# A change to a kernel

A Trainium2 kernel in raw Bass. Each change is traced through the code before it is run; then its result is given, and at the end why.

## The inputs

From the reference program:

~~~python
D_MODEL = 1024
BATCH = 1
SEQ = 1024
DEPTH = 2
DEC_BATCH = 8
DEC_SEQ = 8
PAST_LEN = 1024
PAGE_SIZE = 128
HEAD_DIM = 64
N_HEADS_A = 8
N_HEADS_B = 4
DIL_PAIRS = ((128, 1), (512, 4), (2048, 16))
WIN_MAX = 2048
Q_BLOCK = 128
ROPE_THETA = 500000.0
ROPE_DIM = HEAD_DIM // 4
A_W = N_HEADS_A * HEAD_DIM
B_W = N_HEADS_B * 2 * HEAD_DIM
D_IN = 3 * A_W + 3 * B_W
D_MIX = A_W + B_W
SPLITS = [A_W, 2 * A_W, 3 * A_W, 3 * A_W + B_W, 3 * A_W + 2 * B_W]
POOL_WINDOWS = (2, 4, 8, 16)
POOL_MAX = 16
POOL_STATE = POOL_MAX - 1
POOL_GROUP = D_MODEL // len(POOL_WINDOWS)
D_FF = -(-8 * D_MODEL // (3 * 256)) * 256
N_AB_LAYERS = (DEPTH + 1) // 2
N_POOL_LAYERS = DEPTH // 2
RMS_EPS = 1e-6
SUBLN_EPS = 1e-5
NEG = -1e30
kernel_name = 'hybrid_dilated_diff_pool_decoder_step'
_drawn_inputs = setup_inputs
def setup_inputs(seed: int = 0) -> dict:
    key = jax.random.key(seed)
    ks = jax.random.split(key, 24)
    f32 = jnp.float32
    n_pages = PAST_LEN // PAGE_SIZE
    n_phys = (5 * DEC_BATCH * n_pages + 3) // 4
    win = min(WIN_MAX, PAST_LEN)
    def nrm(k, shape, scale=1.0):
        return jax.random.normal(k, shape, f32) * scale
    perm = jax.random.permutation(ks[7], n_phys)[: DEC_BATCH * n_pages]
    page_table = perm.reshape(DEC_BATCH, n_pages).astype(jnp.int32)
    return {
        'x_prompt': nrm(ks[0], (BATCH, SEQ, D_MODEL)),
        'x_sample': nrm(ks[1], (DEC_BATCH, DEC_SEQ, D_MODEL)),
        'cache_k_b': nrm(ks[2], (N_AB_LAYERS, n_phys, PAGE_SIZE, N_HEADS_B, 2 * HEAD_DIM)),
        'cache_v_b': nrm(ks[3], (N_AB_LAYERS, n_phys, PAGE_SIZE, N_HEADS_B, 2 * HEAD_DIM)),
        'cache_win_k_a': nrm(ks[4], (N_AB_LAYERS, DEC_BATCH, win, N_HEADS_A, HEAD_DIM)),
        'cache_win_v_a': nrm(ks[5], (N_AB_LAYERS, DEC_BATCH, win, N_HEADS_A, HEAD_DIM)),
        'state_pool': nrm(ks[6], (N_POOL_LAYERS, DEC_BATCH, POOL_STATE, D_MODEL)),
        'page_table': page_table,
        'ln_mix': 1.0 + nrm(ks[8], (DEPTH, D_MODEL), 0.05),
        'ln_ffn': 1.0 + nrm(ks[9], (DEPTH, D_MODEL), 0.05),
        'ln_final': 1.0 + nrm(ks[10], (D_MODEL,), 0.05),
        'w_in': nrm(ks[11], (N_AB_LAYERS, D_MODEL, D_IN), D_MODEL ** -0.5),
        'w_out': nrm(ks[12], (N_AB_LAYERS, D_MIX, D_MODEL), D_MIX ** -0.5),
        'lambda_q1': nrm(ks[13], (N_AB_LAYERS, HEAD_DIM), 0.1),
        'lambda_k1': nrm(ks[14], (N_AB_LAYERS, HEAD_DIM), 0.1),
        'lambda_q2': nrm(ks[15], (N_AB_LAYERS, HEAD_DIM), 0.1),
        'lambda_k2': nrm(ks[16], (N_AB_LAYERS, HEAD_DIM), 0.1),
        'subln_g': 1.0 + nrm(ks[17], (N_AB_LAYERS, 2 * HEAD_DIM), 0.05),
        'pool_w': nrm(ks[18], (N_POOL_LAYERS, len(POOL_WINDOWS), POOL_GROUP, POOL_GROUP), POOL_GROUP ** -0.5),
        'pool_scale': 0.5 + nrm(ks[19], (N_POOL_LAYERS, D_MODEL), 0.05),
        'w_gate': nrm(ks[20], (DEPTH, D_MODEL, D_FF), D_MODEL ** -0.5),
        'w_up': nrm(ks[21], (DEPTH, D_MODEL, D_FF), D_MODEL ** -0.5),
        'w_down': nrm(ks[22], (DEPTH, D_FF, D_MODEL), D_FF ** -0.5),
    }
def setup_inputs(seed=0):
    import zlib
    import numpy as np
    out = dict(_drawn_inputs(seed))
    spreads = {}
    factors = {}
    for name, (base, spread) in spreads.items():
        noise = np.random.default_rng([zlib.crc32(name.encode()), seed]).standard_normal(out[name].shape)
        drawn = base * np.exp(spread * noise) if base else spread * noise
        out[name] = jnp.asarray(drawn.astype(out[name].dtype))
    for name, factor in factors.items():
        out[name] = (out[name] * factor).astype(out[name].dtype)
    return out
~~~

## The kernel

This version passes the check below. Parts that the changes do not touch are left out, as marked.

~~~python
from contextlib import ExitStack
import numpy as np
import concourse.bass as bass
from concourse import mybir
F32 = mybir.dt.float32
F32R = mybir.dt.float32r
I32 = mybir.dt.int32
ALU = mybir.AluOpType
ACT = mybir.ActivationFunctionType
AX = mybir.AxisListType
P = 128
D = 1024
KD = D // P
S = 1024
DB, T = 8, 8
NS = DB * T
# ... lines 17 to 20 left out
CH = ((0, 384), (384, 384), (768, 320))
NC = len(CH)
CW = 384
PAST = 1024
# ... lines 25 to 70 left out
    main, head, before, state, rows = [], [], [], [], []
# ... lines 72 to 81 left out
def build_step(nc, d):
    st = ExitStack()
    with st:
# ... lines 85 to 91 left out
        ident = persistent("ident", [P, P])
        ones = persistent("ones", [P, P])
        gains = persistent("gains", [P, 49])
        small = persistent("small", [P, 24])
# ... lines 96 to 120 left out
        toks = placed("toks", rest + 88064, [NS, 6, 512])
# ... lines 122 to 131 left out
        qblk = placed("qblk", q + 34816, [P, 2, DB, 4, 32])
        qcur = placed("qcur", q + 43008, [P, 2, 4, 32])
        knT = placed("knT", q + 44032, [P, 2, 4, NS])
        dmask = placed("dmask", q + 46080, [P, 2, PAST + NS])
        dnew = placed("dnew", q + 54784, [P, 2, 120])
        comb = placed("comb", q + 55744, [P, 3, 32])
# ... lines 138 to 166 left out
        ps = st.enter_context(nc.psum_tensor("ps", [P, 8, 512], F32))
        qs_dram = nc.dram_tensor("q_rows", [2, S, 512], F32, kind="Internal").ap()
        def sem(name):
            return st.enter_context(nc.semaphore(name))
        consts = d["consts"]
        def const(name, rows=P):
            o, n = OFF[name]
            return consts[0:rows, o:o + n]
# ... lines 175 to 206 left out
        proj_done = sem("proj_done")
        proj_rows = sem("proj_rows")
        rotary_products = sem("rotary_products")
        rows_rotated = sem("rows_rotated")
# ... lines 211 to 222 left out
        dec_tables_loaded = sem("dec_tables_loaded")
# ... lines 224 to 227 left out
        dec_q_zeroed = sem("dec_q_zeroed")
        dec_qk_turned = sem("dec_qk_turned")
        dec_qk_ready = sem("dec_qk_ready")
        dec_k_turned = sem("dec_k_turned")
        dec_k_odd = sem("dec_k_odd")
        dec_k_even = sem("dec_k_even")
        dec_q_current = sem("dec_q_current")
# ... lines 235 to 238 left out
        dec_recip = sem("dec_recip")
        dec_weights = sem("dec_weights")
        dec_p_turned = sem("dec_p_turned")
        dec_p_ready = sem("dec_p_ready")
        dec_values_done = sem("dec_values_done")
        dec_rows_out = sem("dec_rows_out")
# ... lines 245 to 250 stand in the diff
        v_loaded = [sem(f"v_loaded{i}") for i in range(2)]
        qk_ready = [sem("q_ready"), sem("k_ready")]
        scores_done = sem("scores_done")
        scores_masked = sem("scores_masked")
        exps_ready = sem("exps_ready")
        second_recip = sem("second_recip")
# ... lines 257 to 304 left out
        def unit_src(kind, layer, b):
            if kind == "out":
                return d["w_out"][0].rearrange("(k p) n -> p k n", p=P)[:, :, b * 256:(b + 1) * 256]
            if kind == "gate":
                return d["w_gate"][layer].rearrange("(k p) n -> p k n", p=P)[:, :, bass.ts(b, 256)]
            if kind == "up":
                return d["w_up"][layer].rearrange("(k p) n -> p k n", p=P)[:, :, bass.ts(b, 256)]
# ... lines 312 to 331 left out
        def gate_up_part(n, first):
            return (n % 2, n // 2) if first else divmod(n, NC)
# ... lines 334 to 407 left out
        def prompt_dve(dve):
            tt, ts, stt = dve.tensor_tensor, dve.tensor_scalar, dve.scalar_tensor_tensor
            def masked(u):
# ... lines 411 to 414 left out
                for s in range(2):
                    bank = score_bank(i, s)
                    dve.memset(small[:, 12 + 2 * (u % 2) + s:13 + 2 * (u % 2) + s], 0.0)
                    dve.tensor_tensor_reduce(sm[:, u % 4, s, 0:n], ps[:, bank:bank + 1 + i // 4].rearrange("p a n -> p (a n)")[:, 0:n],
                                             pmask[:, mix, S - n:S], 1.0, 3.0e38, ALU.add, ALU.min, pstat[:, u % 4, s, 0:1]).then_inc(scores_masked, 1)
            def weights(u):
                pair, mix, i, n = unit_at(u)
                for s in range(2):
                    st_ = pstat[:, u % 4, s]
                    dve.wait_ge(exps_ready, 2 * u + s + 1)
                    if mix and s:
                        dve.reciprocal(st_[:, 1:2], st_[:, 2:3]).then_inc(second_recip, 1)
                        dve.wait_ge(second_recip, u - 31)
                        ts(st_[:, 3:4], st_[:, 1:2], small[:, 6:7], None, ALU.mult).then_inc(weight_ready, 1)
                    else:
                        dve.reciprocal(st_[:, 3:4], st_[:, 2:3]).then_inc(weight_ready, 1)
            def combine(u):
                pair, mix, i, n = unit_at(u)
                if mix:
                    dve.wait_ge(weight_ready, 2 * u + 2)
                    dve.wait_ge(probs_ready, 64 + u - 31)
                    first = sm[:, u % 4, 0, 0:n]
                    stt(first, sm[:, u % 4, 1, 0:n], pstat[:, u % 4, 1, 3:4], first, ALU.mult, ALU.add).then_inc(probs_combined, 1)
# ... lines 438 to 479 left out
        def unit_high(act, n, slot, dst):
            act.wait_ge(unit_loaded[slot], raw_count(n, slot))
            act.activation(dst[:, 0], raw_of(n, slot), ACT.Copy).then_inc(unit_hi, 1)
        def unit_low(dve, n, slot, dst):
            dve.wait_ge(unit_hi, n + 1)
            dve.tensor_tensor(dst[:, 1], raw_of(n, slot), dst[:, 0].bitcast(F32), ALU.subtract).then_inc(unit_lo, 1)
# ... lines 486 to 488 left out
        def head_scale(dve, w):
            _, _, src, _ = head_chunk(w)
            dve.wait_ge(head_spread, w + 1)
            dve.scalar_tensor_tensor(src, src, small[:, 7:8], ps[:, spread_bank(w)], ALU.mult, ALU.mult).then_inc(head_scaled, 1)
# ... lines 493 to 504 left out
        def head_sums(pe, w):
            src, ready = squares_of(w)
            pe.wait_ge(head_squares_ready, ready)
            for t in range(4):
                q_ = pe.matmul(ps[:, 0, 4 * w + t:4 * w + t + 1], src[:, t * P:(t + 1) * P], ones[:, 0:1], start=True, stop=True)
            if w % 4 == 3:
                q_.then_inc(head_squares_summed, 1)
        def head_broadcast(pe, w):
# ... lines 513 to 517 left out
            for t in range(4):
                q_ = pe.matmul(ps[:, spread_bank(w), t * P:(t + 1) * P], ones[:], diag[:, 4 * (w % 2) + t], start=True, stop=True)
            q_.then_inc(head_spread, 1)
        def prompt_act(act):
# ... lines 522 to 541 left out
            def out(pair, g):
# ... lines 543 to 546 left out
                dst = ob[:, j, g * 512:(g + 1) * 512] if mix else xn[:, j, 0, g * 512:(g + 1) * 512]
                act.activation(dst, ps[:, 6 + g], ACT.Copy).then_inc(outputs_hi, 1)
# ... lines 549 to 570 left out
            act.activation(srms[:], ps[:, 3, 0:256], ACT.Sqrt, bias=small[:, 9:10], scale=1.0 / P).then_inc(sample_root, 1)
# ... lines 572 to 578 left out
        def prompt_pe(pe):
# ... lines 580 to 583 left out
            def turn_qk(pair, r):
# ... lines 585 to 589 left out
                for i in range(4):
                    q_ = pe.transpose(ps[:, 4 + t % 2, i * P:(i + 1) * P], qkv[:, pair % 2, part, 4 * half + i], ident[:])
                q_.then_inc(probs_turned, 1)
            def score_pieces(u):
                return [(c0, s) for c0 in range(0, unit_at(u)[3], 512) for s in range(2)]
            def scores(u, pieces):
# ... lines 596 to 604 left out
                for c0, s in pieces:
                    w = min(512, n - c0)
                    rows = head_rows(s)
                    q_ = mm(ps[:, score_bank(i, s) + c0 // 512, 0:w], qk[rows, pair % 2, 0, i * P:(i + 1) * P],
                            qk[rows, pair % 2, 1, c0:c0 + w], start=True, stop=True)
                if pieces[-1] == score_pieces(u)[-1]:
                    q_.then_inc(scores_done, 1)
            def turn_p(u, groups):
# ... lines 613 to 615 left out
                for s, k0, cnt in groups:
# ... lines 617 to 620 left out
                    for k in range(k0, k0 + cnt):
                        q_ = pe.transpose(ps[:, 4 + t % 2, (k - k0) * P:(k - k0 + 1) * P], sm[:, u % 4, s, k * P:(k + 1) * P], ident[:])
                    q_.then_inc(probs_turned, 1)
            def values(u):
# ... lines 625 to 635 left out
                for kt in range(i + 1):
                    for s in range(1 if mix else 2):
                        rows = slice(0, P) if mix else head_rows(s)
                        q_ = mm(ps[rows, 6 + g, (i % 4) * P:(i % 4 + 1) * P], qkv[:, pair % 2, 2, kt, rows], pT[:, u % 2, s, kt],
                                start=(kt == 0), stop=(kt == i))
                q_.then_inc(values_done, 1)
            for r in range(4):
                turn_qk(0, r)
            for step in range(UNITS + VALUE_LAG):
# ... lines 645 to 650 left out
                if 0 <= step - TURN_LAG < UNITS:
                    u = step - TURN_LAG
                    groups = turn_groups(u)
                    first = 1 if unit_at(u)[1] else 2
                    turn_p(u, groups[:first])
                    scores(step, pieces[2:])
                    if groups[first:]:
                        turn_p(u, groups[first:])
# ... lines 659 to 663 left out
                    pe.wait_ge(sample_squares_ready, 1)
                    pe.matmul(ps[:, 3, 0:256], ones[:], ssq[:], start=True, stop=True).then_inc(sample_squares_summed, 1)
                    head_sums(pe, 3)
                if step >= UNITS + 2:
                    head_broadcast(pe, step - UNITS - 2)
                if 0 <= step - VALUE_LAG < UNITS:
                    values(step - VALUE_LAG)
# ... lines 671 to 677 stand in the diff
        def _(sp):
            w_in = d["w_in"][0].rearrange("(k p) n -> p k n", p=P)
            def input_load(i):
                n = input_rows(i)
                if i >= 4:
                    sp.wait_ge(input_transposed, i - 3)
# ... lines 684 to 692 left out
            sp.dma_start(ident[:], const("ident")).then_inc(ident_loaded, 16)
# ... lines 694 to 699 left out
            sp.dma_start(cs[:], const("cs").rearrange("p (i c) -> p i c", i=9)).then_inc(rotary_loaded, 16)
# ... lines 701 to 711 left out
            def load_pages(pages, raw, name, s):
                for j, page in enumerate(pages):
                    sp.dma_start(raw[1][:, j], d[name][0, bass.ds(page, 1)].rearrange("a p h n -> p (a h n)")).then_inc(s[1], 16)
            def page_numbers(b):
                return [sp.value_load(ptab[0:1, bass.ds(b * NPAGE + j, 1)], min_val=0, max_val=NPHYS - 1) for j in range(NPAGE)]
            sp.dma_start(ptab[:], d["page_table"].rearrange("b n -> (b n)").rearrange("(a n) -> a n", a=1)).then_inc(page_table_loaded, 16)
            sp.wait_ge(proj_done, 45)
            load_window(0, kraw, "cache_win_k_a", dec_k_loaded)
# ... lines 720 to 730 stand in the diff
            sp.reg_mov(turned, 8)
            sp.reg_mov(used, 0)
            sp.wait_ge(dec_k_turned, 8)
            load_window(1, kraw, "cache_win_k_a", dec_k_loaded)
            with sp.Fori(0, DB - 2) as b:
                pages = page_numbers(b + 1)
# ... lines 737 to 760 left out
            for pair in range(8):
# ... lines 762 to 770 left out
                if pair == 0:
                    for m, name in enumerate(("maskA", "maskB")):
                        sp.dma_start(pmask[:, m], const(name)).then_inc(mask_loaded, 16)
# ... lines 774 to 810 left out
            for i in range(9):
                n = P if i < 8 else NS
                sp.wait_ge(out_rows_ready, i + 1)
                dst = d["o_y_p"][0, i * P:(i + 1) * P] if i < 8 else d["o_y_s"].rearrange("b t n -> (b t) n")
                sp.dma_start(dst, yrow[0:n, i % 3]).then_inc(out_stored[i % 3], 16)
# ... lines 816 to 818 left out
        def _(pool):
            for g in range(6):
                rot = ROPE0.get(g)
                for i in range(8):
                    t = g * 8 + i
                    if rot is None:
                        pool.wait_ge(proj_rows, g * 9 + i + 1)
                    else:
                        pool.wait_ge(rows_rotated, rot + i + 1)
                    dst = (qs_dram[g // 3, i * P:(i + 1) * P] if g % 3 == 0 else
# ... lines 829 to 834 stand in the diff
                    pool.wait_ge(rows_rotated, rot + 9)
                if g in (4, 5):
                    dst = d["o_kb_s" if g == 4 else "o_vb_s"][0].rearrange("b t h n -> (b t) (h n)")
                    pool.dma_start(dst, toks[:, g]).then_inc(sample_rows_stored, 16)
                if g in (1, 2):
                    dst = d["o_wk_s" if g == 1 else "o_wv_s"][0].rearrange("b t h n -> b t (h n)")
                    for b in range(DB):
                        pool.dma_start(dst[b, PAST - T:PAST], toks[b * T:(b + 1) * T, g]).then_inc(sample_rows_stored, 16)
            pool.wait_ge(sample_rows_stored, 16 * (2 + 2 * DB))
            def move_window(b):
                for src, dst in (("cache_win_k_a", "o_wk_s"), ("cache_win_v_a", "o_wv_s")):
                    a, o = (d[n][0, bass.ds(b, 1)].rearrange("a t h n -> (a t) (h n)") for n in (src, dst))
                    pool.dma_start(o[0:PAST - T], a[T:PAST]).then_inc(windows_moved, 16)
            for u in range(UNITS):
# ... lines 849 to 852 left out
                for s in range(1 if mix else 2):
                    pool.wait_ge(weight_ready, 2 * u + s + 1)
                    buf = sm[:, u % 4, s, 0:n]
                    pool.tensor_tensor(buf, buf, pstat[:, u % 4, s, 3:4].to_broadcast([P, n]), ALU.mult).then_inc(probs_ready, 1)
            for w in range(8):
# ... lines 858 to 860 left out
                for t in range(4):
                    r = pool.tensor_tensor(diag[:, 4 * (w % 2) + t], ident[:],
                                           obstat[:, 1, 4 * w + t:4 * w + t + 1].to_broadcast([P, P]), ALU.mult)
                r.then_inc(head_diags, 1)
            pool.wait_ge(windows_moved, 32 * DB)
            pool.dma_start(d["o_pl_s"][0][:, 0:STATE - T], d["state_pool"][0][:, T:STATE]).then_inc(state_stored, 16)
            pool.wait_ge(bands_loaded, 32)
            for i in range(9):
                rows = Y(i).rearrange("p (k n) -> p k n", n=P)
                n = P if i < 8 else NS
                pool.wait_ge(rows_scaled, i + 1)
                pool.tensor_tensor(rows, rows, pool_gain()[0:n], ALU.mult).then_inc(rows_ready, 1)
            pool.wait_ge(rows_ready, 9)
            pool.dma_start(d["o_pl_p"][0, 0], Y(7)[P - STATE:P]).then_inc(state_stored, 16)
            for b in range(DB):
                pool.dma_start(d["o_pl_s"][0, b, STATE - T:STATE], Y(8)[b * T:(b + 1) * T]).then_inc(state_stored, 16)
            pool.wait_ge(state_stored, 160)
        @block.scalar
        def _(act):
            def input_square(i):
# ... lines 881 to 886 left out
                act.activation(xstat[0:n, i, 1:2], xstat[0:n, i, 0:1], ACT.Sqrt, bias=small[0:n, 8:9], scale=1.0 / D).then_inc(input_rooted, 1)
# ... lines 888 to 895 left out
            def proj_hi(m):
                g, half = divmod(m, 2)
                act.wait_ge(proj_w_loaded[m % 2], 16 * (m // 2 + 1))
                if g >= 2:
                    act.wait_ge(proj_done, 9 * (g - 1))
                act.activation(wp[:, g % 2, 0, 4 * half:4 * half + 4], wpraw[:, m % 2], ACT.Copy).then_inc(proj_w_hi, 1)
            def proj_out(m):
                g, i = divmod(m, 9)
                act.wait_ge(proj_done, m + 1)
                if i < 8:
# ... lines 906 to 908 left out
                    act.activation(tok[:, t % 3], ps[:, proj_bank(m)], ACT.Copy).then_inc(proj_rows, 1)
                else:
                    act.activation(toks[:, g], ps[0:NS, proj_bank(m)], ACT.Copy).then_inc(proj_rows, 1)
# ... lines 912 to 925 left out
            act.activation(small[0:1, 2:4], small[0:1, 0:2], ACT.Exp).then_inc(lambda_exps, 1)
# ... lines 927 to 937 left out
            def dec_evac(tr):
                for j in range(0, 8, 2):
                    act.wait_ge(dec_k_turned, tr + j + 1)
                    act.activation(dkT[:, :, j * P:(j + 1) * P], TK(j), ACT.Copy).then_inc(dec_k_even, 1)
            def out_rows(dd):
                act.wait_ge(dec_values_done, dd + 1)
# ... lines 944 to 948 left out
            def dec_act(b, m, last=False):
                dd = b * 2 + m
                first = isinstance(dd, int) and dd == 0
                act.wait_ge(dec_negmax, dd + 1)
# ... lines 953 to 956 left out
                if not last:
                    act.wait_ge(dec_scores_done, dd + 1)
# ... lines 959 to 997 left out
            def hidden(layer, b, par):
                g0 = b * GU_PER + FFN_G[layer]
                first = isinstance(b, int) and b == 0
                act.wait_ge(group_done, FFN_A[layer] if first else b * ADD_PER + (FFN_A[layer] - ADD_PER))
# ... lines 1002 to 1120 left out
            for i in range(9):
                n = P if i < 8 else NS
# ... lines 1123 to 1125 left out
                act.activation(ystat[0:n, i, 1:2], ystat[0:n, i, 0:1], ACT.Sqrt, bias=small[0:n, 8:9],
                               scale=1.0 / D).then_inc(out_roots, 1)
        @block.vector
        def _(dve):
            tt, ts, stt = dve.tensor_tensor, dve.tensor_scalar, dve.scalar_tensor_tensor
            dve.memset(ones[:], 1.0).then_inc(fills_done, 1)
            dve.memset(small[:, 8:9], 1e-6).then_inc(fills_done, 1)
            dve.memset(small[:, 9:10], 1e-5).then_inc(fills_done, 1)
            def input_scale(i):
# ... lines 1135 to 1138 left out
                stt(xrow[0:n, i % 2], xin[0:n, i % 4], xstat[0:n, i, 2:3], first_gain[0:n], ALU.mult, ALU.mult).then_inc(input_scaled, 1)
# ... lines 1140 to 1149 left out
            def rotate(g, i):
                n = P if i < 8 else NS
                rows = tok[:, (g * 8 + i) % 3] if i < 8 else toks[:, g]
# ... lines 1153 to 1156 left out
                dve.wait_ge(proj_rows, g * 9 + i + 1)
                tt(co, r16, cs[0:n, i:i + 1, 0:16].to_broadcast([n, 8, 16]), ALU.mult).then_inc(rotary_products, 1)
                tt(si, r16, cs[0:n, i:i + 1, 16:32].to_broadcast([n, 8, 16]), ALU.mult).then_inc(rotary_products, 1)
                dve.wait_ge(rotary_products, 2 * c + 2)
                tt(r16[:, :, 0:8], co[:, :, 0:8], si[:, :, 8:16], ALU.subtract)
                tt(r16[:, :, 8:16], co[:, :, 8:16], si[:, :, 0:8], ALU.add).then_inc(rows_rotated, 1)
# ... lines 1163 to 1175 left out
            for j in range(2):
                dve.tensor_tensor_reduce(lamtmp[:, j], lamrow[:, 2 * j], lamrow[:, 2 * j + 1], 1.0, 0.0, ALU.mult, ALU.add,
                                         small[0:1, j:j + 1]).then_inc(lambda_dots, 1)
# ... lines 1179 to 1183 left out
            tt(small[0:1, 10:11], small[0:1, 2:3], small[0:1, 3:4], ALU.subtract).then_inc(small_ready, 1)
            dve.wait_ge(small_ready, 1)
            ts(small[0:1, 4:5], small[0:1, 10:11], LAM0, None, ALU.add).then_inc(small_ready, 1)
# ... lines 1187 to 1189 left out
            dve.tensor_copy(small[:, 5:6], ps[:, 2, 0:1]).then_inc(small_ready, 1)
            ts(small[:, 6:7], ps[:, 2, 0:1], -1.0, None, ALU.mult).then_inc(small_ready, 1)
            dve.wait_ge(gains_ready, 1)
            ts(small[:, 7:8], gains[:, 48:49], 1.0 - LAM0, None, ALU.mult).then_inc(small_ready, 1)
            dve.wait_ge(small_ready, 5)
            rotate(0, 8)
            proj_lo(4)
            proj_lo(5)
            for g in range(1, 6):
                for i in range(9 if g in ROPE0 else 0):
                    rotate(g, i)
# ... lines 1201 to 1223 stand in the diff
                    dve.tensor_copy(dkT[:, :, j * P:(j + 1) * P], TK(j)).then_inc(dec_k_odd, 1)
# ... lines 1225 to 1231 stand in the diff
                dve.wait_ge(dec_masked, dd + 1)
                ts(dstat[:, m, 1:2], dstat[:, m, 0:1], -0.125, None, ALU.mult).then_inc(dec_negmax, 1)
                if not final:
                    next_q(b + 1, m)
                if not (final and m):
                    dec_evac(dd * 8 + 8)
                dve.wait_ge(dec_exps, dd + 1)
                dve.reciprocal(dstat[:, m, 3:4], dstat[:, m, 2:3]).then_inc(dec_recip, 1)
                dve.wait_ge(dec_recip, dd + 1)
                mix_w = (dmix[:, 1, 0:32], comb[:, 2]) if m else (dmix[:, 0], comb[:, 0:2].rearrange("p a n -> p (a n)"))
                ts(*mix_w, dstat[:, m, 3:4], None, ALU.mult).then_inc(dec_weights, 1)
# ... lines 1243 to 1251 stand in the diff
            dec_dve(DB - 1, 0, True)
            dec_dve(DB - 1, 1, True)
            prompt_dve(dve)
            dve.wait_ge(attn_hi, 1)
            tt(xn[:, 0:4, 1, S:NT], osam[:, 0], xn[:, 0:4, 0, S:NT].bitcast(F32), ALU.subtract).then_inc(attn_lo, 1)
            for w in range(5):
# ... lines 1258 to 1261 left out
            def lo(n, slot, dst):
                unit_low(dve, n, slot, dst)
            def chunk_fold(r, c, k):
# ... lines 1265 to 1270 left out
                tt(sums[:, c0:c0 + cn], sums[:, c0:c0 + cn], sq_[:, fold % 2, 0:cn], ALU.add).then_inc(squares_added, 1)
# ... lines 1272 to 1276 left out
            def chunk_piece(r, f):
# ... lines 1278 to 1284 left out
                stt(pieces[:, f % 4, 0:cn], x[:, k, c0:c0 + cn], gains[:, GAIN[r] + k:GAIN[r] + k + 1], sums[:, c0:c0 + cn],
                    ALU.mult, ALU.mult).then_inc(norm_pieces, 1)
# ... lines 1287 to 1305 left out
            stt(samples, samples, small[:, 7:8], srms[:], ALU.mult, ALU.mult).then_inc(sample_scaled, 1)
# ... lines 1307 to 1309 left out
            def add(a, idx, k, c, scale=None):
                c0, cn = CH[c]
                dst = x[:, k, c0:c0 + cn]
                dve.wait_ge(group_done, a + 1)
                if scale is None:
                    tt(dst, ps[:, 4 + idx % 4, 0:cn], dst, ALU.add).then_inc(group_added, 1)
                else:
                    stt(dst, ps[:, 4 + idx % 4, 0:cn], scale, dst, ALU.mult, ALU.add).then_inc(group_added, 1)
            def hidden(layer, b, par):
                g0 = b * GU_PER + FFN_G[layer]
                first = isinstance(b, int) and b == 0
                for n in range(GU_PER + 1):
                    if n < GU_PER:
                        dve.wait_ge(silu_ready, g0 + (n + 1))
                        if not (first and layer == 0 and n < 2):
                            dve.wait_ge(hidden_lo, g0 + (n - 1))
                        cn = CH[gate_up_part(n, first)[1]][1]
                        tt(act_h[:, n % 2, 0:cn], act_s[:, n % 2, 0:cn], ps[:, 2 * (n % 2) + 1, 0:cn], ALU.mult).then_inc(hidden_ready, 1)
                    if n >= 1:
                        j, c = gate_up_part(n - 1, first)
# ... lines 1330 to 1333 left out
                    if n == 3 and not first:
                        ffn_lo(layer, b - 1, "down", 1 - par)
                    if n == 1 and first and layer == 1:
                        chunk_rest(3, 2)
            def adds(layer, b, splits=()):
                for idx in range(ADD_PER):
                    add(b * ADD_PER + (FFN_A[layer] + idx), idx, *divmod(idx, NC))
# ... lines 1341 to 1449 left out
            def out_row(i):
                n = P if i < 8 else NS
# ... lines 1452 to 1456 left out
                stt(yrow[0:n, i % 3], R2(i % 2, n), ystat[0:n, i, 2:3], final_gain[0:n], ALU.mult, ALU.mult).then_inc(out_rows_ready, 1)
            dve.wait_ge(final_gain_loaded, 16)
            for idx in range(ADD_PER):
                c, k = divmod(idx, KD)
                add(LAST_A + idx, idx, k, c)
# ... lines 1462 to 1466 left out
        def _(pe):
            mm = pe.matmul
            def product(out, pairs, last=None):
                n = len(pairs)
                for i, (w, m) in enumerate(pairs):
                    for q_, (a, b_) in enumerate(((1, 0), (0, 1), (0, 0))):
                        r = mm(out, w(a), m(b_), start=(i == 0 and q_ == 0), stop=(i == n - 1 and q_ == 2))
                return r
            def turn_input(i):
# ... lines 1476 to 1479 left out
                for k in range(KD):
                    r = pe.transpose(T2(0, n)[:, k], xin[0:n, i % 4, k * P:(k + 1) * P], ident[0:n, 0:n])
                r.then_inc(input_transposed, 1)
            def turn_scaled(i):
# ... lines 1484 to 1487 left out
                for k in range(KD):
                    r = pe.transpose(T2(1, n)[:, k], xrow[0:n, i % 2, k * P:(k + 1) * P], ident[0:n, 0:n])
                r.then_inc(scaled_turned, 1)
            def first_projection(i):
                n = input_rows(i)
                pe.wait_ge(scaled_lo, i + 1)
                if i >= 4:
                    pe.wait_ge(proj_rows, i - 3)
                for k in range(KD):
                    if i == 0 and k % 4 == 0:
                        pe.wait_ge(proj_w_lo, k // 4 + 1)
                    for q_, (a, b_) in enumerate(((1, 0), (0, 1), (0, 0))):
                        r = mm(ps[0:n, proj_bank(i)], xn[:, k, a, i * P:i * P + n], wp[:, 0, b_, k], start=(k == 0 and q_ == 0),
                               stop=(k == KD - 1 and q_ == 2))
                r.then_inc(proj_done, 1)
# ... lines 1503 to 1510 left out
            pe.transpose(ps[:, 3, 0:49], grow[:], ident[0:49, 0:49]).then_inc(gains_transposed, 1)
# ... lines 1512 to 1514 left out
            mm(ps[:, 2, 0:1], ones[0:1, :], small[0:1, 4:5], start=True, stop=True).then_inc(lambda_broadcast, 1)
# ... lines 1516 to 1520 left out
            for g in range(1, 6):
                pe.wait_ge(proj_w_lo, 2 * g + 2)
                for i in range(9):
                    n = P if i < 8 else NS
                    m = g * 9 + i
                    pe.wait_ge(proj_rows, max(m - 7, 9) if m >= 12 else m - 7)
                    if m in (10, 11):
# ... lines 1528 to 1547 stand in the diff
            def dec_scores(b, m):
                dd = b * 2 + m
                pe.wait_ge(dec_q_current, dd + 1)
                pe.wait_ge(dec_k_even, dd * 4 + 4)
                pe.wait_ge(dec_k_odd, dd * 4 + 4)
                if not (isinstance(dd, int) and dd == 0):
                    pe.wait_ge(dec_masked, dd)
                for a in range(3):
                    for jp in range(4):
# ... lines 1557 to 1567 stand in the diff
            def dec_values(b, m):
                dd = b * 2 + m
                pe.wait_ge(dec_p_ready, dd + 1)
                pe.wait_ge(dec_rows_out, dd)
                pe.wait_ge(dec_v_loaded[m], (b + 1) * (128 if m else 16))
                for j in range(9):
                    for jp in range(4):
                        rows, cols = slice(32 * jp, 32 * jp + 32), slice(jp * P, (jp + 1) * P)
                        w, v = ((dpT[:, m, j, rows], vraw[m][:, j, cols]) if j < 8 else
                                (dpT[0:NS, m, 8, rows], toks[:, 3 * m + 2, cols]))
                        q_ = mm(ps[rows, 3, 0:P], w, v, start=(j == 0), stop=(j == 8))
                q_.then_inc(dec_values_done, 1)
            def dec_combine(dd, m):
                pe.wait_ge(dec_rows_out, dd + 1)
                pe.wait_ge(dec_weights, dd + 1)
                if m:
                    mm(ps[:, 3, 256:288], dom[:], dmix[:, 1, 0:32], start=True, stop=True).then_inc(dec_combined, 1)
                else:
                    for hf in range(2):
                        h64 = slice(64 * hf, 64 * hf + 64)
                        q_ = mm(ps[h64, 3, 256:288], dom[:, h64], dmix[:, 0, 32 * hf:32 * hf + 32], start=True, stop=True)
                    q_.then_inc(dec_combined, 1)
            def dec_step(b, m, last=False):
                dd = b * 2 + m
                nxt = (b + 1, 0) if m else (b, 1)
                if not last:
# ... lines 1594 to 1603 stand in the diff
            dec_step(0, 1)
            with pe.Fori(1, DB - 1) as b:
                dec_step(b, 0)
                dec_step(b, 1)
            dec_step(DB - 1, 0)
            dec_step(DB - 1, 1, True)
            dec_combine(2 * DB - 1, 1)
# ... lines 1611 to 1618 left out
            def first_out_group():
# ... lines 1620 to 1622 left out
                for k in range(KD):
                    if k >= HEADS:
                        pe.wait_ge(attn_lo, k - HEADS + 2)
                    for q_, (a, b_) in enumerate(((1, 0), (0, 1), (0, 0))):
                        r = mm(ps[:, 4, 0:cn], ws[0][:, a, k * 256:k * 256 + P], xn[:, k, b_, c0:c0 + cn], start=(k == 0 and q_ == 0),
                               stop=(k == KD - 1 and q_ == 2))
# ... lines 1629 to 1652 left out
            def hidden(layer, b):
                g0 = b * GU_PER + FFN_G[layer]
                first = isinstance(b, int) and b == 0
                pe.wait_ge(unit_lo, unit_of(layer, "gate" if first else "up", b) + 1)
                for n in range(GU_PER):
                    j, c = gate_up_part(n, first)
                    if first and j == 0:
                        f0 = HL0[1 + 2 * layer] + 8 * (c + 1)
                        pe.wait_ge(norm_lo, f0)
                    if not (first and layer == 0 and n < 2):
                        pe.wait_ge(hidden_ready, g0 + (n - 1))
                    elif n == 0:
                        pe.wait_ge(roots_ready, 2)
                    if first and layer == 1 and n == 0:
                        pe.wait_ge(roots_ready, 5)
                    for a_ in range(2):
                        if first and n == 0 and a_:
                            chunk_sum(1 + 2 * layer, 2)
                        if first and n == 0 and a_:
                            pe.wait_ge(unit_lo, unit_of(layer, "up", 0) + 1)
                        q_ = product(ps[:, 2 * (n % 2) + a_, 0:CH[c][1]],
                                     [(lambda a, k=k: ws[a_][:, a, k * 256 + j * P:k * 256 + j * P + P], moving(k, c)) for k in range(KD)])
                    q_.then_inc(gate_up_done, 1)
            def turn_rows(i):
                n = P if i < 8 else NS
# ... lines 1678 to 1680 left out
                for k in range(KD):
                    q_ = pe.transpose(R2(i % 2, n)[:, k * P:(k + 1) * P], x[:, k, i * P:i * P + n], ident[:])
                q_.then_inc(rows_turned, 1)
            def turn_out(i):
                n = P if i < 8 else NS
# ... lines 1686 to 1688 left out
                for k in range(KD):
                    q_ = pe.transpose(R2(i % 2, n)[:, k * P:(k + 1) * P], x[:, k, i * P:i * P + n], ident[:])
                q_.then_inc(out_turned, 1)
            def down(layer, b, par):
                pe.wait_ge(hidden_lo, b * GU_PER + (FFN_G[layer] + GU_PER))
                pe.wait_ge(unit_lo, unit_of(layer, "down", b) + 1)
                last = isinstance(b, int)
# ... lines 1696 to 1714 left out
            def band(c, k):
# ... lines 1716 to 1725 left out
                for i in range(3 * c, 3 * c + 3):
                    o = ps[:, bank, (i % 3) * P:(i % 3 + 1) * P]
                    if i == 8:
                        pe.wait_ge(state_loaded, 16)
                        mm(o[:, 0:NS], stin[:, cols], bands[0:DB * STATE, 640 + g * NS:640 + (g + 1) * NS], start=True, stop=False)
                        q_ = mm(o[:, 0:NS], Y(8)[:, cols], bands[0:NS, 896 + g * NS:896 + (g + 1) * NS], start=False, stop=True)
                    elif i == 0:
                        mm(o[:, 0:16], Y(0)[:, cols], bands[:, 512 + g * 16:528 + g * 16], start=True, stop=True)
                        q_ = mm(o[:, 16:P], Y(0)[:, cols], bands[:, g * P + 16:(g + 1) * P], start=True, stop=True)
                    else:
                        mm(o, Y(i)[:, cols], bands[:, g * P:(g + 1) * P], start=True, stop=False)
                        q_ = mm(o[:, 0:16], Y(i - 1)[:, cols], bands[:, 576 + g * 16:592 + g * 16], start=False, stop=True)
                q_.then_inc(band_done, 1)
# ... lines 1739 to 1792 left out
~~~

## The check

Each version is built for the chip and then run in the instruction-level simulator with its race detector on. The run must end, and the outputs must be finite and agree with the reference within bounds. A version can fail by a data race, a semaphore race, a deadlock, NaN or inf, wrong values, a read of memory that it has not written, or a refusal by the build. The simulator fills memory that was never written with NaN and refuses most reads of bytes that still belong to an earlier tile.

## Change 1, to the kernel above

~~~diff
--- before.py
+++ after.py
@@ -245,6 +245,7 @@
         dec_combined = sem("dec_combined")
         dec_stored = sem("dec_stored")
         dec_mask_ready = sem("dec_mask_ready")
+        dec_mask_zeroed = sem("dec_mask_zeroed")
         dec_comb_ready = sem("dec_comb_ready")
         mask_loaded = sem("mask_loaded")
         qk_loaded = [sem(f"qk_loaded{i}") for i in range(2)]
@@ -671,7 +672,7 @@
             for w in range(2, 4):
                 head_broadcast(pe, w)
         def TK(j):
-            return ps[:, 4 + j % 2].rearrange("p (k n) -> p k n", n=P)
+            return ps[:, 4 + j % 3].rearrange("p (k n) -> p k n", n=P)
         KINDS = ("gate", "up", "down")
         TWOS = (PAIRS - 1) // 2
         @block.sync
@@ -720,11 +721,7 @@
             load_window(0, vraw, "cache_win_v_a", dec_v_loaded)
             sp.wait_ge(page_table_loaded, 16)
             pages = page_numbers(0)
-            sp.wait_ge(proj_rows, 54)
-            sp.wait_ge(rows_rotated, 36)
-            for name, dst in (("decA", dmask[:, 0, 0:PAST]), ("newA", dnew[:, 0]), ("newB", dnew[:, 1]), ("comb0", comb[:, 0]),
-                              ("comb1", comb[:, 1])):
-                sp.dma_start(dst, const(name)).then_inc(dec_tables_loaded, 16)
+            sp.wait_ge(proj_done, 54)
             load_pages(pages, kraw, "cache_k_b", dec_k_loaded)
             load_pages(pages, vraw, "cache_v_b", dec_v_loaded)
             turned, used = (sp.alloc_register(n) for n in ("turned", "used"))
@@ -829,6 +826,12 @@
                            d[{1: "o_wk_p", 2: "o_wv_p", 4: "o_kb_p", 5: "o_vb_p"}[g]][0, 0, i * P:(i + 1) * P]
                            .rearrange("t h n -> t (h n)"))
                     pool.dma_start(dst, tok[:, t % 3]).then_inc(rows_stored[t % 3], 16)
+                if g == 5:
+                    pool.wait_ge(proj_done, 54)
+                    for name, dst in (("decA", dmask[:, 0, 0:PAST]), ("newA", dnew[:, 0]), ("newB", dnew[:, 1]),
+                                      ("comb0", comb[:, 0]), ("comb1", comb[:, 1])):
+                        pool.dma_start(dst, const(name)).then_inc(dec_tables_loaded, 16)
+                    pool.memset(dmask[:, 1, 0:PAST], 0.0).then_inc(dec_mask_zeroed, 1)
                 if rot is None:
                     pool.wait_ge(proj_rows, g * 9 + 9)
                 else:
@@ -1201,23 +1204,21 @@
                 if g + 2 < 6:
                     proj_lo(2 * g + 4)
                     proj_lo(2 * g + 5)
-            dve.wait_ge(dec_tables_loaded, 80)
-            dve.memset(dmask[:, 1, 0:PAST], 0.0).then_inc(dec_mask_ready, 1)
-            dve.memset(qblk[:], 0.0).then_inc(dec_q_zeroed, 1)
-            stt(comb[:, 2], comb[:, 1], small[:, 6:7], comb[:, 0], ALU.mult, ALU.add).then_inc(dec_comb_ready, 1)
-            dve.wait_ge(dec_q_zeroed, 1)
-            dve.wait_ge(dec_qk_turned, 4)
-            for m in range(2):
-                for jp in range(4):
-                    for hf in range(2):
-                        h64 = slice(64 * hf, 64 * hf + 64)
-                        dve.tensor_copy(qblk[h64, m, :, jp, 8 * hf:8 * hf + 8],
-                                        ps[h64, 2 * m, 64 * jp:64 * jp + 64].rearrange("p (b t) -> p b t", t=T)).then_inc(dec_qk_ready, 1)
-                dve.tensor_copy(knT[:, m], ps[:, 2 * m + 1, 0:256].rearrange("p (j n) -> p j n", n=NS)).then_inc(dec_qk_ready, 1)
-            dve.wait_ge(dec_qk_ready, 18)
+            def query_blocks(m):
+                dve.wait_ge(dec_qk_turned, 2 * m + 2)
+                for hf in range(2):
+                    h64 = slice(64 * hf, 64 * hf + 64)
+                    dve.tensor_copy(qblk[h64, m, :, :, 8 * hf:8 * hf + 8],
+                                    ps[h64, 3 * m, 0:256].rearrange("p (j b t) -> p b j t", j=4, t=T)).then_inc(dec_qk_ready, 1)
+                dve.tensor_copy(knT[:, m], ps[:, 6 * m + 1, 0:256].rearrange("p (j n) -> p j n", n=NS)).then_inc(dec_qk_ready, 1)
+                dve.wait_ge(dec_qk_ready, 3 * m + 3)
+            def next_query(b, m):
+                dve.tensor_copy(qcur[:, m], qblk[:, m, bass.ds(b, 1)].rearrange("p a j n -> p (a j) n")).then_inc(dec_q_current, 1)
+            def next_mask(b, m):
+                dve.tensor_copy(dmask[:, m, PAST:PAST + NS], dnew[:, m, bass.ds(b * -8 + 56, NS)]).then_inc(dec_mask_ready, 1)
             def next_q(b, m):
-                dve.tensor_copy(qcur[:, m], qblk[:, m, bass.ds(b, 1)].rearrange("p a j n -> p (a j) n")).then_inc(dec_q_current, 1)
-                dve.tensor_copy(dmask[:, m, PAST:PAST + NS], dnew[:, m, bass.ds(b * -8 + 56, NS)]).then_inc(dec_mask_ready, 1)
+                next_query(b, m)
+                next_mask(b, m)
             def dec_evac(tr):
                 for j in range(1, 8, 2):
                     dve.wait_ge(dec_k_turned, tr + j + 1)
@@ -1225,7 +1226,7 @@
             def dec_dve(b, m, final):
                 dd = b * 2 + m
                 dve.wait_ge(dec_scores_done, dd + 1)
-                dve.wait_ge(dec_mask_ready, dd + 2)
+                dve.wait_ge(dec_mask_ready, dd + 1)
                 dve.memset(small[:, 11:12], 0.0)
                 dve.tensor_tensor_reduce(dse[:, m], ps[:, 0:3].rearrange("p a n -> p (a n)")[:, 0:PAST + NS], dmask[:, m], 1.0,
                                          -3.0e38, ALU.add, ALU.max, dstat[:, m, 0:1]).then_inc(dec_masked, 1)
@@ -1243,9 +1244,18 @@
                 dve.wait_ge(dec_p_turned, dd + 1)
                 dve.tensor_copy(dpT[:, m, 0:8], ps[:, 6:8].rearrange("p a (k n) -> p (a k) n", n=P))
                 dve.tensor_copy(dpT[0:64, m, 8], ps[0:64, 3, P:2 * P]).then_inc(dec_p_ready, 1)
-            next_q(0, 0)
+            dve.wait_ge(proj_done, 54)
+            dve.memset(qblk[:], 0.0).then_inc(dec_q_zeroed, 1)
+            dve.wait_ge(dec_q_zeroed, 1)
+            query_blocks(0)
+            next_query(0, 0)
+            dec_evac(0)
+            dve.wait_ge(dec_tables_loaded, 80)
+            dve.wait_ge(dec_mask_zeroed, 1)
+            next_mask(0, 0)
+            stt(comb[:, 2], comb[:, 1], small[:, 6:7], comb[:, 0], ALU.mult, ALU.add).then_inc(dec_comb_ready, 1)
+            query_blocks(1)
             next_q(0, 1)
-            dec_evac(0)
             with dve.Fori(0, DB - 1) as b:
                 dec_dve(b, 0, False)
                 dec_dve(b, 1, False)
@@ -1528,20 +1538,22 @@
                         pe.wait_ge(small_ready, 5)
                     product(ps[0:n, m % 8], [(lambda a, k=k: xn[:, k, a, i * P:i * P + n], lambda a, k=k: wp[:, g % 2, a, k])
                                              for k in range(KD)]).then_inc(proj_done, 1)
-            pe.wait_ge(proj_rows, 54)
+            pe.wait_ge(proj_rows, 52)
             pe.wait_ge(rows_rotated, 36)
             for m in range(2):
                 for a in range(2):
                     for jp in range(4):
-                        q_ = pe.transpose(ps[:, 2 * m + a, 64 * jp:64 * jp + 64], toks[:, 3 * m + a, jp * P:(jp + 1) * P], ident[0:NS, 0:NS])
+                        q_ = pe.transpose(ps[:, (6 if a else 3) * m + a, 64 * jp:64 * jp + 64], toks[:, 3 * m + a, jp * P:(jp + 1) * P], ident[0:NS, 0:NS])
                     q_.then_inc(dec_qk_turned, 1)
             def dec_transposes(b, m):
                 dd = b * 2 + m
                 first = isinstance(b, int) and b == 0 and m == 0
                 pe.wait_ge(dec_k_loaded[m], (b + 1) * (128 if m else 16))
                 for j in range(8):
-                    if not (first and j < 2):
-                        pe.wait_ge(dec_k_odd if j % 2 else dec_k_even, dd * 4 + j // 2)
+                    if j >= 3:
+                        pe.wait_ge(dec_k_even if j % 2 else dec_k_odd, dd * 4 + (j - 1) // 2)
+                    elif j < 2 and not first:
+                        pe.wait_ge(dec_k_odd if j else dec_k_even, dd * 4)
                     for jp in range(4):
                         q_ = pe.transpose(TK(j)[:, jp], kraw[m][:, j, jp * P:(jp + 1) * P], ident[:])
                     q_.then_inc(dec_k_turned, 1)
@@ -1557,11 +1569,13 @@
                         mv = knT[:, m, jp] if a == 2 else dkT[:, jp, a * 512:(a + 1) * 512]
                         q_ = mm(ps[32 * jp:32 * jp + 32, a, 0:(64 if a == 2 else 512)], qcur[:, m, jp], mv, start=True, stop=True)
                 q_.then_inc(dec_scores_done, 1)
-            def dec_turn(dd, m):
+            def dec_turn(dd, m, last):
                 pe.wait_ge(dec_exps, dd + 1)
                 pe.wait_ge(dec_p_ready, dd)
-                for j in range(8):
-                    if j == 7:
+                for j in (4, 5, 6, 7, 0, 1, 2, 3):
+                    if j == 0 and not last:
+                        pe.wait_ge(dec_k_odd, dd * 4 + 7)
+                    if j == 3:
                         pe.wait_ge(dec_stored, dd)
                     pe.transpose(ps[:, 6 + j // 4, (j % 4) * P:(j % 4 + 1) * P], dse[:, m, j * P:(j + 1) * P], ident[:])
                 pe.transpose(ps[0:NS, 3, P:2 * P], dse[:, m, PAST:PAST + NS], ident[:]).then_inc(dec_p_turned, 1)
@@ -1594,10 +1608,11 @@
                     dec_transposes(*nxt)
                 if not (isinstance(dd, int) and dd == 0):
                     dec_combine(b * 2 + (m - 1), 1 - m)
-                dec_turn(dd, m)
+                dec_turn(dd, m, last)
                 if not last:
                     dec_scores(*nxt)
                 dec_values(b, m)
+            pe.wait_ge(proj_rows, 54)
             dec_transposes(0, 0)
             dec_scores(0, 0)
             dec_step(0, 0)
~~~

### Trace

1. Hunks in order.
- New semaphore `dec_mask_zeroed`.
- `TK(j)` goes from banks 4 and 5 to banks 4, 5 and 6.
- SP drops the five table loads. Its wait on `proj_rows` 54 and `rows_rotated` 36 becomes `proj_done` 54, ahead of `load_pages`.
- Pool, at g == 5, waits `proj_done` 54, issues the five table DMAs and memsets `dmask[:, 1, 0:PAST]`.
- DVE's prologue becomes `query_blocks`, `next_query` and `next_mask`. The query PSUM banks become 0, 1, 3, 7, and `dec_qk_ready` counts 6 instead of 18.
- `dec_dve` waits `dec_mask_ready` dd+1. DVE start-up is reordered, with `dec_evac(0)` earlier.
- PE waits `proj_rows` 52 before the query transposes, gets new waits in `dec_transposes`, a new order in `dec_turn`, and a wait for 54 before `dec_transposes(0, 0)`.

2. Query transposes after `proj_rows` 52. Projection m lands in `ps[..., m % 8]` for the late groups. With 52 evacuations done, only m = 52 (bank 4) and m = 53 (bank 5) may still be read by ACT. The expression `(6 if a else 3) * m + a` gives 0, 1, 3, 7, last used by m = 48, 49, 51, 47, all evacuated. The inputs are `toks` rows 0, 1, 3, 4, whose latest evacuation is m = 44, and `rows_rotated` 36 covers their rotation. No conflict on banks 4 and 5, because `pe.wait_ge(proj_rows, 54)` precedes the first `TK` write.

3. Readers of those banks. `query_blocks(m)` reads `ps[h64, 3 * m, ...]` (0, 3) and `6 * m + 1` (1, 7), which match. It waits `dec_qk_turned` 2, then 4, for the two transposes groups per m. The merged copy writes `[64, 8, 4, 8]` into `qblk` from the `p b j t` view, the same shape, with three free dims on one partition range; each (j, b, t) column goes to block b, head j, column 8·hf + t, as the eight old copies did. Increments per m are 2 + 1 = 3, and the waits are 3 and 6.

4. Is bank 0, 1, 3 or 7 overwritten before it is read? `dec_scores(0, 0)` writes 0 to 2 after `dec_q_current` 1, which follows the wait for 3. Banks 7 and 3 are first overwritten in `dec_turn(0)`, after `dec_exps` 1; that depends on `dec_negmax` from `dec_dve(0, 0)`, which DVE issues after the wait for 6. Both are ordered.

5. Three-bank rotation. Tiles 0, 3, 6 use bank 4; 1, 4, 7 use bank 5; 2, 5 use bank 6. Tile j needs tile j-3 evacuated, and that tile has the other parity.
- j=3: even dd·4+1 (tile 0). j=4: odd dd·4+1 (tile 1). j=5: even +2 (tile 2).
- j=6: odd +2 (tile 3). j=7: even +3 (tile 4).
- All agree with `dd * 4 + (j - 1) // 2`.

Across steps, j=0 waits even dd·4 (previous tile 6) and j=1 waits odd dd·4 (previous tile 7). j=2 has no wait; its previous tile is 5, the third odd evacuation, covered by the j=1 wait just before.

6. Bank 6 is also the destination of `dec_turn` for j = 0 to 3. Can tile 2 of step dd+1 overwrite probabilities of dd-1 before DVE copies `ps[:, 6:8]`? PE has already passed `pe.wait_ge(dec_p_ready, dd)` in `dec_values` of dd-1, whose increment sits on the second copy, behind the bank copy on the same engine. The Trainium skill's PSUM page states that VectorE's queue is strict FIFO; the increment follows both. At dd = 0 no such copy exists.

7. The reverse: `dec_turn(dd)` overwriting tiles 2 and 5 of dd+1. Before j=0, `dec_k_odd` must reach dd·4+7 = (dd+1)·4+3, the third odd tile, tile 5. Tile 2 was covered by PE's own j=5 wait. At dd=0 the value is 7, in a middle step dd=7 it is 35, and at dd=14 it is 63 of 64. With `last` (dd=15) there is no next tile set, and the earlier tile 5 was evacuated before `dec_scores`. Bank 7, written first, holds no `TK` tile. The `dec_stored` wait still precedes the bank 3 transposes, since j=3 is now the last of the eight.

8. Could that new wait deadlock? DVE reaches `dec_evac(dd * 8 + 8)` in `dec_dve(dd)` after `dec_negmax`, before waiting for `dec_exps` or `dec_p_turned`. Its transposes were issued earlier on PE. ACT supplies the even tiles after `dec_scores_done` dd+1, already reached. No cycle appears.

9. Start-up cycle. `dec_transposes(0, 0)` at j=4 needs DVE's `dec_evac(0)`; DVE first needs `proj_done` 54 and `dec_qk_turned` 2, both earlier on PE. `dec_scores(0, 0)` needs `dec_q_current` 1, issued before `dec_evac(0)`. The tables come from Pool, which waits only on `proj_done` 54 after issuing its g=5 stores. Nothing loops back.

10. Counters. `next_mask` raises `dec_mask_ready` to 1 and 2 at start; `dec_dve(0)` needs 1, `dec_dve(1)` needs 2, and `next_q(b + 1, m)` supplies dd+3. With the memset's increment gone, dd+1 is the exact count. `dec_tables_loaded` is still 5 × 16 = 80, and DVE waits for it and `dec_mask_zeroed` before `dnew`, `comb` or `dmask` is used. Waits on `dec_qk_ready` elsewhere are not printed.

11. Removed waits against memory reuse. Pool has passed `rows_rotated` at rot+9 for g=4 and `proj_rows` 53 by the new block, so of what the old waits covered only the last `toks` evacuation is unordered with its writes; `toks` sits under `rest` and stays live. DVE's memset of `qblk` follows its own rotations and `proj_done` 54, the end of PE's reads of `xn` and `wp`. For SP's page loads, the old waits never covered the last `tok` stores, so `tok` was not under them; the last rotations of g=4, (4, 8) among them, are no longer ordered ahead. The placement of `kraw[1]`, `vraw[1]` and the rotary scratch is left out. The window loads already use `proj_done` 45, when one `wp` half falls free, and 54 frees the other half: consistent, though not proven.

12. Legality: Pool's memset and DMAs touch SBUF and DRAM only; no dtype changes are seen. One more semaphore is added; the full count is not visible.

13. Weighing. The riskiest new access is bank 6 shared by `TK` and `dec_turn`; it closes with `pe.wait_ge(dec_k_odd, dd * 4 + 7)` one way and `dec_values`' wait on `dec_p_ready` the other. The remaining doubt is a data race through the hidden placements under SP's weaker wait. A pass is the forecast.

Verdict before the run: it passes the check (chance of passing: 84 in 100).

### Result

The version passed the check. It also gave the right result on a Trainium2 chip.

## Why change 1 passed

A near version failed with a data race:

~~~text
PsumBankConflict: PSUM bank conflict (core 0): DVE READ(ps) and the earlier PE WRITE(ps) both use PSUM bank 2, partitions 0-31, and nothing orders them: the earlier instruction is PE instruction #1499 and engine DVE is only synchronized with PE instructions through #1490.
Prior Instruction I-8147 :  PE Matmult out=[dt.float32@ps_set+1024:[[4096, 32], [1, 64]]] in=[dt.float32@knT_90_set:[[512, 128], [1, 64]], dt.float32@qcur_89_set:[[256, 128], [1, 32]]] start_tensor_calc=True stop_tensor_calc=True tile_size=(128, 32) tile_position=(0, 0) 
[cut]
~~~

From that version to this one:

~~~diff
--- before.py
+++ after.py
@@ -1210,6 +1210,6 @@
                     h64 = slice(64 * hf, 64 * hf + 64)
                     dve.tensor_copy(qblk[h64, m, :, :, 8 * hf:8 * hf + 8],
-                                    ps[h64, 2 * m, 0:256].rearrange("p (j b t) -> p b j t", j=4, t=T)).then_inc(dec_qk_ready, 1)
-                dve.tensor_copy(knT[:, m], ps[:, 2 * m + 1, 0:256].rearrange("p (j n) -> p j n", n=NS)).then_inc(dec_qk_ready, 1)
+                                    ps[h64, 3 * m, 0:256].rearrange("p (j b t) -> p b j t", j=4, t=T)).then_inc(dec_qk_ready, 1)
+                dve.tensor_copy(knT[:, m], ps[:, 6 * m + 1, 0:256].rearrange("p (j n) -> p j n", n=NS)).then_inc(dec_qk_ready, 1)
                 dve.wait_ge(dec_qk_ready, 3 * m + 3)
             def next_query(b, m):
@@ -1544,5 +1544,5 @@
                 for a in range(2):
                     for jp in range(4):
-                        q_ = pe.transpose(ps[:, 2 * m + a, 64 * jp:64 * jp + 64], toks[:, 3 * m + a, jp * P:(jp + 1) * P], ident[0:NS, 0:NS])
+                        q_ = pe.transpose(ps[:, (6 if a else 3) * m + a, 64 * jp:64 * jp + 64], toks[:, 3 * m + a, jp * P:(jp + 1) * P], ident[0:NS, 0:NS])
                     q_.then_inc(dec_qk_turned, 1)
             def dec_transposes(b, m):
~~~

The easiest place to break is the start. `next_query(0, 0)` now releases `dec_scores(0, 0)` through `dec_q_current` before `query_blocks(1)` has read its PSUM rows. Those scores write banks 0, 1 and 2. The changed indices put the second pair's transposes in `ps[h64, 3 * m, ...]` and `6 * m + 1`, banks 3 and 7 at m = 1, outside the scores' reach. Those banks are next written in `dec_turn`, behind `pe.wait_ge(dec_exps, dd + 1)`. ACT's wait on `dec_negmax` leads there, and DVE raises it only after `query_blocks(1)`. Banks 0 and 1 are read before `dec_q_current` 1, behind `dve.wait_ge(dec_qk_ready, 3 * m + 3)`.

The near version used `2 * m` and `2 * m + 1`, so m = 1 sat in banks 2 and 3. Its message names a PE Matmult over `knT` and `qcur` writing bank 2, which is the a = 2 product of `dec_scores`, and a DVE read with nothing ordering them. The DVE side is cut; it is likely the `qblk` copy of `query_blocks(1)`. The kernel before the change kept banks 0 to 3 safe by waiting `dec_qk_ready` 18 before any `next_q`.

The rule is the message's, and the Trainium skill's PSUM page agrees: two engines on one bank and quadrant must be ordered.

The trace in hindsight. The forecast was right. Step 4 decided it: it asked whether banks 0, 1, 3 or 7 are overwritten before they are read, and closed banks 3 and 7 with the `dec_exps` and `dec_negmax` chain. Step 13 ranked bank 6 as the riskiest access, but the near run's fault was in step 4's area.

Step 8's claim about ACT's even tiles rested on left-out lines, as did step 4's link from `dec_negmax` to `dec_exps`. Step 11 left the placement of `kraw[1]`, `vraw[1]` and the rotary scratch open; the simulator's pass shows no race there under its detector.

To carry over. When a prologue is split so that a consumer starts after the first half, list the PSUM banks that consumer writes and check that the second half's unread results lie in none of them.
